# A change to a kernel

A Trainium2 kernel in raw Bass. Each change is traced through the code before it is run; then its result is given, and at the end why.

## The inputs

From the reference program:

~~~python
D_MODEL = 1024
BATCH = 1
SEQ = 2048
DEPTH = 1
DEC_BATCH = 8
DEC_SEQ = 8
PAST_LEN = 16384
PAGE_SIZE = 128
MIX_WIDTH = D_MODEL
POOL_WIDTH = MIX_WIDTH // 2
SSM_WIDTH = MIX_WIDTH - POOL_WIDTH
POOL_WINDOWS = (2, 4, 8, 16)
N_POOL_GROUPS = len(POOL_WINDOWS)
POOL_GROUP = POOL_WIDTH // N_POOL_GROUPS
POOL_BUF = max(POOL_WINDOWS) - 1
SSM_GROUP = 16
N_SSM_GROUPS = SSM_WIDTH // SSM_GROUP
SSM_STATE = 64
DT_MIN = 1e-3
DT_MAX = 1e-1
N_EXPERT_GROUPS = 4
EXPERTS_PER_GROUP = 4
N_EXPERTS = N_EXPERT_GROUPS * EXPERTS_PER_GROUP
EXPERT_TOP_K = 2
EXPERT_HIDDEN = 256
N_MOD = 6
EPS = 1e-6
kernel_name = 'hybrid_pool_s5_hmoe_adaln_step'
~~~

The reference program's inputs, by name, type and shape:

~~~text
x_prompt: float32 [1, 2048, 1024]
x_sample: float32 [8, 8, 1024]
c_prompt: float32 [1, 1024]
c_sample: float32 [8, 1024]
state_pool: float32 [1, 8, 15, 512]
state_ssm_re: float32 [1, 8, 32, 64]
state_ssm_im: float32 [1, 8, 32, 64]
w_ada: float32 [1, 1024, 6144]
b_ada: float32 [1, 6144]
norm1_g: float32 [1, 1024]
w_in: float32 [1, 1024, 1024]
pool_w: float32 [1, 4, 128, 128]
pool_scale: float32 [1, 512]
ssm_a_re: float32 [1, 32, 64]
ssm_a_im: float32 [1, 32, 64]
ssm_log_dt: float32 [1, 32]
ssm_b_re: float32 [1, 32, 64, 16]
ssm_b_im: float32 [1, 32, 64, 16]
ssm_c_re: float32 [1, 32, 16, 64]
ssm_c_im: float32 [1, 32, 16, 64]
ssm_d: float32 [1, 32, 16]
glu_w: float32 [1, 512, 512]
glu_b: float32 [1, 512]
w_out: float32 [1, 1024, 1024]
norm2_g: float32 [1, 1024]
router_w1: float32 [1, 1024, 4]
router_b1: float32 [1, 4]
router_w2: float32 [1, 4, 1024, 4]
router_b2: float32 [1, 4, 4]
exp_w_gate: float32 [1, 16, 1024, 256]
exp_w_up: float32 [1, 16, 1024, 256]
exp_w_down: float32 [1, 16, 256, 1024]
final_norm_g: float32 [1024]
~~~

## The kernel

This version passes the check below. Parts that the changes do not touch are left out, as marked.

~~~python
from contextlib import ExitStack
import numpy as np
import concourse.bass as bass
from concourse import mybir
F32 = mybir.dt.float32
F32R = mybir.dt.float32r
I32 = mybir.dt.int32
ALU = mybir.AluOpType
ACT = mybir.ActivationFunctionType
AX_X = mybir.AxisListType.X
P = 128
D = 1024
KD = D // P
HALF = D // 2
QH = HALF // P
TP = 2048
NSEQ = 8
LSEQ = 8
TS = NSEQ * LSEQ
TOK = TP + TS
ROWS = NSEQ + 1
BLK = 512
NBLK = TP // BLK
TPB = BLK // P
STEP = 8
NCH = TOK // STEP
PCH = TP // STEP
G = 32
GH = 16
NS = 64
PAIRS = G // 2
# ... lines 32 to 35 left out
FH = 256
NT = (TOK + P - 1) // P
EPS = 1e-6
MAXT = (2 * TOK + NE * (P - 1)) // P // 2 * 2
class Chain:
    def __init__(self, eng, sem):
        self.eng, self.sem, self.base, self.n = eng, sem, 0, 0
    def link(self, ins):
        self.n += 1
        ins.then_inc(self.sem, 1)
        self.eng.wait_ge(self.sem, self.base + self.n)
class Core:
# ... lines 48 to 54 left out
    def sem(self, name):
        self.own.append(self.nc.alloc_semaphore(name=name))
        return self.own[-1]
# ... lines 58 to 67 left out
def adaln_first(k, a, s1, w_hi, w_lo, xraw, A1, B1):
    nc = k.nc
    k.stage = "adaln_first"
    with ExitStack() as st:
# ... lines 72 to 80 left out
        c_in, small_in, silu_done, ct_ps, ada_mm, ada_row, modt_ps, modt_sb, w1_hi, w1_lo, ident_ok = [
            k.sem(n) for n in ("c_in", "small_in1", "silu_done", "ct_ps", "ada_mm", "ada_row", "modt_ps",
                               "modt_sb", "w1_hi", "w1_lo", "ident_ok")]
        raw_in = [k.sem(f"raw1_in{i}") for i in range(2)]
        NA = 2 * D // BLK
        with nc.Block() as block:
            @block.sync
            def _(sp):
# ... lines 89 to 95 left out
                for j in range(NA + 2):
# ... lines 97 to 99 left out
                    sp.dma_start(raw[:, j % 2], src).then_inc(raw_in[j % 2], 16)
# ... lines 101 to 109 left out
            def _(act):
                act.wait_ge(c_in, 32)
                act.activation(cs[:], c_sb[:], ACT.Silu).then_inc(silu_done, 1)
                for h in range(2):
                    act.wait_ge(raw_in[(NA + h) % 2], 16 * ((NA + h) // 2 + 1))
                    act.copy(w_hi[:, :, h * BLK:(h + 1) * BLK], raw[:, (NA + h) % 2]).then_inc(w1_hi, 1)
            @block.tensor
            def _(pe):
# ... lines 118 to 124 left out
                for j in range(NA):
                    pe.wait_ge(raw_in[j % 2], 16 * (j // 2 + 1))
# ... lines 127 to 138 left out
            def _(dve):
# ... lines 140 to 151 left out
                for h in range(2):
                    dve.wait_ge(w1_hi, h + 1)
                    dve.tensor_tensor(w_lo[:, :, h * BLK:(h + 1) * BLK], raw[:, (NA + h) % 2],
                                      w_hi[:, :, h * BLK:(h + 1) * BLK].bitcast(F32), ALU.subtract).then_inc(w1_lo, 1)
def in_projection(k, a, s1, w_hi, w_lo, xraw, A1, B1, u_pool, u_ssm):
    nc = k.nc
    k.stage = "in_projection"
    with ExitStack() as st:
# ... lines 160 to 168 left out
        sq_done, ms_done, rt_done, rstd_done, xn_done, t_done, hf_done, hi_done, lo_done, mm_done, u_evac = [
            k.sem(n) for n in ("sq_done", "ms_done", "rt_done", "rstd_done", "xn_done", "t_done", "hf_done",
                               "hi_done", "lo_done", "mm_done", "u_evac")]
        ust_out = [k.sem(f"ust_out{i}") for i in range(2)]
# ... lines 173 to 177 left out
        with nc.Block() as block:
            @block.sync
            def _(sp):
                for u in range(2):
                    sp.sem_inc(ust_out[u], 16)
                def stores(b, w):
                    for m in range(KD):
                        sp.wait_ge(u_evac, UE0 + 8 * b + m + 1)
                        sp.sem_inc(s1["store_go"], 1)
                        if m < QH:
                            dst = u_pool[m * P:(m + 1) * P, bass.ds(b * BLK, w)]
                            sp.dma_start(dst, ust[:, m % 2, 0:w]).then_inc(ust_out[m % 2], 16)
                        else:
                            c0 = NSEQ + b * (BLK // STEP) if w == BLK else 0
                            dst = u_ssm[(m - QH) * P:(m - QH + 1) * P, :, bass.ds(c0, w // STEP)]
                            sp.dma_start(dst, ust[:, m % 2, 0:w].rearrange("p (s c) -> p s c", s=STEP)
                                         ).then_inc(ust_out[m % 2], 16)
                with sp.Fori(0, NBLK - 1) as b:
                    row = sp.snap(b * BLK + BLK)
                    sp.wait_ge(xn_done, b + 1)
                    sp.dma_start(xraw[:], a["x_prompt"][0, bass.ds(row, BLK), :]
# ... lines 199 to 207 left out
            def _(act):
                act.sem_inc(u_evac, UE0)
# ... lines 210 to 218 left out
                def modulate(b, t, first=False):
                    act.wait_ge(t_done, 8 * b + t + 1)
                    if not (first and t < 2):
# ... lines 222 to 224 left out
                def evac(b, m, w):
                    act.wait_ge(mm_done, MM0 + 8 * b + m + 1)
                    act.wait_ge(ust_out[m % 2], 16 * (4 * b + m // 2) + 16)
                    if m < QH:
                        act.copy(ust[:, m % 2, 0:w], psM[:, m % 2, 0:w]).then_inc(u_evac, 1)
                    else:
                        act.copy(ust[:, m % 2, 0:w].rearrange("p (s c) -> p c s", s=STEP),
                                 psM[:, m % 2, 0:w].rearrange("p (c s) -> p c s", s=STEP)).then_inc(u_evac, 1)
                norm(0, P, TPB)
                for t in range(KD):
                    modulate(0, t, first=True)
# ... lines 236 to 249 left out
            def _(dve):
                def norm(b, rows, tiles, first=False):
# ... lines 252 to 258 left out
                    if not first:
# ... lines 260 to 264 left out
                def split(b, t, w, par):
                    dve.wait_ge(hf_done, 8 * b + t + 1)
                    hi = hT_hi[:, par, t, 0:w] if isinstance(par, int) else \
                        hT_hi[:, bass.ds(par, 1), t, 0:w].rearrange("p a n -> p (a n)")
                    lo = hT_lo[:, par, t, 0:w] if isinstance(par, int) else \
                        hT_lo[:, bass.ds(par, 1), t, 0:w].rearrange("p a n -> p (a n)")
                    dve.tensor_copy(hi, hf[:, t % 2, 0:w]).then_inc(hi_done, 1)
                    dve.wait_ge(hi_done, 8 * b + t + 1)
                    dve.tensor_tensor(lo, hf[:, t % 2, 0:w], hi.bitcast(F32), ALU.subtract).then_inc(lo_done, 1)
                norm(0, P, TPB, first=True)
                for t in range(KD):
                    split(0, t, BLK, 0)
                with dve.Fori(0, NBLK - 1) as b:
                    norm(b + 1, P, TPB)
                    dve.wait_ge(mm_done, MM0 + 8 * b)
                    for t in range(KD):
                        split(b + 1, t, BLK, (b + 1) & 1)
                norm(NBLK, TS, 1)
                dve.wait_ge(mm_done, MM0 + 8 * (NBLK - 1))
                for t in range(KD):
# ... lines 285 to 292 left out
                    split(NBLK, t, TS, NBLK % 2)
            @block.tensor
            def _(pe):
                pe.sem_inc(mm_done, MM0)
                def turn(b, t, rows, tiles, first=False):
                    if t == 0:
                        pe.wait_ge(xn_done, b + 1)
                    if not (first and t < 2):
# ... lines 301 to 305 left out
                def product(b, m, w, par):
# ... lines 307 to 309 left out
                    for t in range(KD):
                        r = [x[:, par, t, 0:w] if isinstance(par, int) else
                             x[:, bass.ds(par, 1), t, 0:w].rearrange("p a n -> p (a n)") for x in (hT_hi, hT_lo)]
                        mm = matmul3(pe, psM[:, m % 2, 0:w], w_hi[:, t, m * P:(m + 1) * P],
                                     w_lo[:, t, m * P:(m + 1) * P], r[0], r[1], t == 0, t == KD - 1)
                    mm.then_inc(mm_done, 1)
                for t in range(KD):
                    turn(0, t, P, TPB, first=True)
# ... lines 318 to 337 left out
ADA_W = 128
ADA_FIRST = 2 * D
ADA_N = (6 * D - ADA_FIRST) // ADA_W
ZP = BUF + TP
ZS = BUF + LSEQ
def mixers(k, a, o, mod_d, u_pool, u_ssm, mix_d, g_d):
    nc = k.nc
    k.stage = "mixers"
    with ExitStack() as st:
# ... lines 347 to 371 left out
        PW = k.sb(st, "PW", [P, 2, STEP + 1, PAIRS])
# ... lines 373 to 403 left out
        s = {n: k.sem(n) for n in names}
        raw_in = [k.sem(f"raw3_in{i}") for i in range(2)]
        mod_out = [k.sem(f"mod_out{i}") for i in range(2)]
        y_out = [k.sem(f"y_out{i}") for i in range(2)]
        p_out = [k.sem(f"p_out{i}") for i in range(2)]
        order = ["hist", "C", "h0", "np_s", "np_p", "tab"] + [f"VB{i}" for i in range(8)] + \
# ... lines 410 to 412 left out
        PB = [(j * BLK, BLK) for j in range(NBLK)] + [(TP, TS)]
        with nc.Block() as block:
            @block.sync
            def _(sp):
# ... lines 417 to 428 left out
                for q in range(QH):
                    sp.dma_start(zs[:, q, :, BUF:ZS], u_pool[q * P:(q + 1) * P, TP:TOK]
                                 .rearrange("p (b j) -> p b j", b=NSEQ)).then_inc(s["zs_in"], 16)
                sp.dma_start(zsrow, u_pool[:, TP:TOK].rearrange("(q p) j -> p q j", p=P)).then_inc(s["zt_in"], 16)
                sp.dma_start(ztail, u_pool[:, TP - BUF:TP].rearrange("(q p) j -> p q j", p=P)).then_inc(s["zt_in"], 16)
# ... lines 434 to 440 left out
                def ada_load(j, u):
                    c0 = sp.snap((j + u) * ADA_W + ADA_FIRST) if not isinstance(j, int) else (j + u) * ADA_W + ADA_FIRST
                    sp.wait_ge(s["ada2_mm"], j + u + 1)
                    sp.dma_start(raw[:, u], ada[:, :, bass.ds(c0, ADA_W)]).then_inc(raw_in[u], 16)
                    sp.dma_start(brow[:, u, :], a["b_ada"][:, bass.ds(c0, ADA_W)]).then_inc(raw_in[u], 16)
# ... lines 446 to 454 left out
            def _(pool):
# ... lines 456 to 462 left out
                for q, w in enumerate(WINDOWS):
                    if q:
                        pool.wait_ge(s["p_mm"], 5 * q)
                    pool.dma_start(z[:, 0, BUF:ZP], u_pool[q * P:(q + 1) * P, 0:TP]).then_inc(s["z_in"], 16)
# ... lines 467 to 486 left out
                    pool.tensor_tensor(zc[:, BUF:ZP], zc[:, BUF:ZP], z[:, 0, BUF:ZP], ALU.subtract).then_inc(s["pooled"], 1)
                    pool.tensor_tensor(pooled_s[:].rearrange("p (b j) -> p b j", b=NSEQ), sc[:, :, BUF:ZS],
                                       zs[:, q, :, BUF:ZS], ALU.subtract).then_inc(s["pooled"], 1)
            @block.tensor
            def _(pe):
                pe.sem_inc(s["ada2_mm"], 2)
# ... lines 493 to 499 left out
                def ada(j0, j1):
                    with pe.Fori(j0, j1 - 1, 2) as j:
                        for u in range(2):
                            pe.wait_ge(raw_in[u], 16 * j + 32)
# ... lines 504 to 509 left out
                def pooled_product(q):
# ... lines 511 to 513 left out
                    for j, (c0, w) in enumerate(PB):
# ... lines 515 to 517 left out
                        rhs = src[:, BUF + c0:BUF + c0 + w] if w == BLK else pooled_s[:]
# ... lines 519 to 527 left out
                for i in range(2):
                    for p in range(PAIRS):
                        c0 = (i * PAIRS + p) * GH
                        mm = pe.transpose(x[:, c0:c0 + GH], crow[:, i, p * P:(p + 1) * P], idt[0:GH, 0:GH])
# ... lines 532 to 547 left out
                x = slot("tab")
# ... lines 549 to 562 left out
                for f in range(8):
                    x = slot(f"KK{f}")
                    for j in range(4):
                        p, g2 = 4 * (f // 2) + j, f % 2
                        r = slice(NS * g2, NS * g2 + NS)
# ... lines 568 to 584 left out
                for g in range(G):
# ... lines 586 to 588 left out
                    r = slice(NS * g2, NS * g2 + NS)
# ... lines 590 to 602 left out
            def _(act):
                act.sem_inc(s["a_evac"], 2)
                for u in range(2):
                    act.sem_inc(mod_out[u], 16)
                def evac(n, out, rows=P, w=BLK, func=None, f=None):
# ... lines 608 to 612 left out
                    (act.activation(out, x, func) if func else act.copy(out, x)).then_inc(s["x_evac"], 1)
                def ada(j0, j1):
                    with act.Fori(j0, j1 - 1, 2) as j:
                        for u in range(2):
                            c0 = act.snap((j + u) * ADA_W + ADA_FIRST)
                            act.wait_ge(mod_out[u], 8 * j + 16)
                            act.wait_ge(s["ada2_mm"], j + u + 3)
                            act.copy(modrow[:, u, :], psA[0:ROWS, u, 0:ADA_W]).then_inc(s["a_evac"], 1)
                            act.wait_ge(s["a_evac"], j + u + 3)
                            act.dma_start(mod_d[:, bass.ds(c0, ADA_W)], modrow[:, u, :]).then_inc(mod_out[u], 16)
                def pooled_out(q):
                    for j, (c0, w) in enumerate(PB):
# ... lines 625 to 631 left out
                        act.dma_start(mix_d[q * P:(q + 1) * P, c0:c0 + w], pst[:, n % 2, 0:w]).then_inc(p_out[n % 2], 16)
# ... lines 633 to 638 left out
                evac("tab", sm[:, 0:3, :].rearrange("p a k -> p (a k)"), w=3 * PAIRS)
# ... lines 640 to 688 left out
            def _(dve):
                ch = Chain(dve, s["dve3"])
                tt, ts, stt = dve.tensor_tensor, dve.tensor_scalar, dve.scalar_tensor_tensor
                def exp(out, x, t, ti):
                    ch.link(ts(t[0], x, 1.0 / LN2, ROUND, ALU.mult, ALU.add))
                    ch.link(ts(t[0], t[0], ROUND, None, ALU.subtract))
# ... lines 695 to 713 left out
                dve.wait_ge(s["x_evac"], at["tab"] + 1)
# ... lines 715 to 718 left out
                ch.link(ts(S[11], S[11], ROUND, None, ALU.subtract))
# ... lines 720 to 730 left out
                R, I = (lambda j: PW[:, 0, j, :]), (lambda j: PW[:, 1, j, :])
                dve.memset(PW[:, 0, 0, :], 1.0)
                dve.memset(PW[:, 1, 0, :], 0.0)
                tt(R(1), S[5], S[10], ALU.mult)
                ch.link(tt(I(1), S[5], S[9], ALU.mult))
                def cmul(outr, outi, ar, ai, br, bi, t, neg_i=False):
# ... lines 737 to 740 left out
                    tt(outr, t[0], t[1], ALU.subtract)
                    if neg_i:
                        ch.link(stt(out=outi, in0=t[2], scalar=-1.0, in1=t[3], op0=ALU.mult, op1=ALU.subtract))
# ... lines 744 to 753 left out
                ch.link(ts(S[12], R(1), 1.0, None, ALU.subtract))
# ... lines 755 to 763 left out
                ch.link(tt(S[16], S[16], S[17], ALU.subtract))
# ... lines 765 to 771 left out
                for hp in range(2):
                    ks = slice(8 * hp, 8 * hp + 8)
# ... lines 774 to 781 left out
                dve.sem_inc(s["wb_ready"], 1)
                dve.wait_ge(s["x_evac"], at["C"] + 1)
                for hp in range(4):
                    ks = slice(4 * hp, 4 * hp + 4)
# ... lines 786 to 793 left out
                dve.sem_inc(s["cl_ready"], 1)
# ... lines 795 to 820 left out
                while m < PCH:
                    hm = min(m, 64)
                    for c0 in range(0, m, hm):
                        t4 = [vb[:, j * 1024:j * 1024 + PAIRS * hm].rearrange("p (k c) -> p k c", k=PAIRS) for j in range(4)]
                        bc = [S[20 + i].unsqueeze(2).broadcast_to([P, PAIRS, hm]) for i in range(2)]
                        cmul(E[:, 0, :, m + c0:m + c0 + hm], E[:, 1, :, m + c0:m + c0 + hm], E[:, 0, :, c0:c0 + hm],
                             E[:, 1, :, c0:c0 + hm], bc[0], bc[1], t4)
# ... lines 828 to 844 left out
                with dve.Fori(0, PAIRS - 1, 2) as p0:
                    ch.base, ch.n = p0 * (PER // 2) + n0, 0
                    hr, hi = [H[:, i, bass.ds(p0, 2), NSEQ + 1:NCH + 1] for i in range(2)]
                    er, ei = [E[:, i, bass.ds(p0, 2), :] for i in range(2)]
# ... lines 849 to 854 left out
                    ch.link(tt(hi, t[2], t[3], ALU.subtract))
                    for j in range(2):
                        rho = sm[:, 6, bass.ds(p0 + j, 1)].broadcast_to([P, PCH])
                        for i in range(2):
                            row = H[:, i, bass.ds(p0 + j, 1), NSEQ + 1:NCH + 1].rearrange("p a c -> p (a c)")
# ... lines 860 to 865 left out
                    tt(hr, t[0], t[1], ALU.subtract)
                    ch.link(tt(hi, t[2], t[3], ALU.add))
                    dve.sem_inc(s["h_ready"], 1)
                assert ch.n == PER
def glu(k, a, g_d, mix_d, wo_hi, wo_lo):
    nc = k.nc
    k.stage = "glu"
    CB = BLK // STEP
    with ExitStack() as st:
# ... lines 875 to 883 left out
        wraw = k.sb(st, "wraw", [P, 2, KD, BLK // 2])
        psG = k.ps(st, "psG", [P, 2, BLK])
        gw_in, gb_in, gw_h, gw_l, ghi, glo, g_mm, sg_done, mo_done, wo_h, wo_l = [
            k.sem(n) for n in ("gw_in", "gb_in", "gw_h", "gw_l", "ghi", "glo", "g_mm", "sg_done", "mo_done",
                               "wo_h", "wo_l")]
        g_in = [k.sem(f"g_in{i}") for i in range(2)]
        mo_out = [k.sem(f"mo_out{i}") for i in range(2)]
        wraw_in = [k.sem(f"wraw_in{i}") for i in range(2)]
        WP = D // (BLK // 2)
        with nc.Block() as block:
            def g_load(sp, b, u, w):
                c0 = b * CB + NSEQ if w == BLK else 0
                for q in range(QH):
                    sp.dma_start(gf[:, u, q, 0:w].rearrange("p (s c) -> p s c", s=STEP),
                                 g_d[q * P:(q + 1) * P, :, bass.ds(c0, w // STEP)]).then_inc(g_in[u], 16)
# ... lines 899 to 911 left out
            def _(pool):
                w = a["w_out"][0].rearrange("(k p) n -> p k n", p=P)
                for i in range(WP):
                    if i >= 2:
                        pool.wait_ge(wo_l, i - 1)
                    pool.dma_start(wraw[:, i % 2], w[:, :, i * BLK // 2:(i + 1) * BLK // 2]).then_inc(wraw_in[i % 2], 16)
# ... lines 918 to 924 left out
            def _(act):
                act.wait_ge(gw_in, 16)
                act.copy(gw_hi[:], gw[:]).then_inc(gw_h, 1)
                act.wait_ge(gb_in, 16)
                for b in range(NBLK + 1):
# ... lines 930 to 933 left out
                    act.copy(g_hi[:, u, :, 0:w], gf[:, u, :, 0:w]).then_inc(ghi, 1)
                    if b < WP:
                        act.wait_ge(wraw_in[b % 2], 16 * (b // 2 + 1))
                        act.copy(wo_hi[:, :, b * BLK // 2:(b + 1) * BLK // 2], wraw[:, b % 2]).then_inc(wo_h, 1)
# ... lines 938 to 948 left out
            def _(dve):
                dve.wait_ge(gw_h, 1)
                dve.tensor_tensor(gw_lo[:], gw[:], gw_hi[:].bitcast(F32), ALU.subtract).then_inc(gw_l, 1)
                for b in range(NBLK + 1):
                    u, w = b % 2, BLK if b < NBLK else TS
                    dve.wait_ge(ghi, b + 1)
                    dve.tensor_tensor(g_lo[:, u, :, 0:w], gf[:, u, :, 0:w], g_hi[:, u, :, 0:w].bitcast(F32),
                                      ALU.subtract).then_inc(glo, 1)
                    if b < WP:
                        dve.wait_ge(wo_h, b + 1)
                        c = slice(b * BLK // 2, (b + 1) * BLK // 2)
                        dve.tensor_tensor(wo_lo[:, :, c], wraw[:, b % 2], wo_hi[:, :, c].bitcast(F32), ALU.subtract
# ... lines 961 to 985 left out
def out_projection(k, a, mod_d, mix_d, x2_d, h2_d, wo_hi, wo_lo, lg):
# ... lines 987 to 989 left out
    with ExitStack() as st:
        mixf = k.sb(st, "mixf", [P, 2, KD, P])
# ... lines 992 to 1008 left out
        (rows_in, rw_in, a2_done, mhi, mlo, o_mm, o_tmp, x2_done, sq, ms, rt, rstd, h2_half, h2_done, h_t, h_ev, r_mm,
         lg_done, mz) = [k.sem("o_" + n) for n in (
            "rows_in", "rw_in", "a2_done", "mhi", "mlo", "mm", "tmp", "x2_done", "sq", "ms", "rt", "rstd",
            "h2_half", "h2_done", "h_t", "h_ev", "r_mm", "lg_done", "mz")]
        m_in = [k.sem(f"m_in{i}") for i in range(2)]
        xt_in = [k.sem(f"xt_in{i}") for i in range(2)]
        xt_out = [k.sem(f"xt_out{i}") for i in range(2)]
        h2_out = [k.sem(f"h2_out{i}") for i in range(2)]
        LAST = NT - 1
        mixv = mix_d.rearrange("(k p) n -> p k n", p=P)
        x_s = a["x_sample"].rearrange("b t d -> (b t) d")
        with nc.Block() as block:
            @block.sync
            def _(sp):
                for i, (dst, c0) in enumerate(((g1, 2 * D), (sh2, 3 * D), (a2, 4 * D))):
                    sp.dma_start(dst[:, 0, :], mod_d[0:1, c0:c0 + D].broadcast_to([P, D])).then_inc(rows_in, 16)
                    sp.dma_start(dst[0:TS, 1, :], mod_d[1:ROWS, c0:c0 + D].unsqueeze(1)
                                 .broadcast_to([NSEQ, LSEQ, D])).then_inc(rows_in, 16)
                sp.dma_start(n2[:], a["norm2_g"].broadcast_to([P, D])).then_inc(rows_in, 16)
                sp.dma_start(rw[:, :, 0:4], a["router_w1"][0].rearrange("(k p) n -> p k n", p=P)).then_inc(rw_in, 16)
                for g in range(4):
                    sp.dma_start(rw[:, :, 4 + 4 * g:8 + 4 * g], a["router_w2"][0, g].rearrange("(k p) n -> p k n", p=P)
                                 ).then_inc(rw_in, 16)
# ... lines 1032 to 1040 stand in the diff
                    sp.wait_ge(h2_done, t + 1)
# ... lines 1042 to 1059 stand in the diff
                for u in range(2):
                    sp.wait_ge(xt_out[u], 16 * ((NT + 1 - u) // 2))
                    sp.wait_ge(h2_out[u], 16 + 16 * ((NT + 1 - u) // 2))
            @block.scalar
            def _(act):
                def split_hi(t, u):
                    act.wait_ge(m_in[u], 8 * t + 16 - 8 * u)
                    if not isinstance(t, int) or t >= 1:
                        act.wait_ge(o_mm, t)
                    act.copy(m_hi[:, u], mixf[:, u]).then_inc(mhi, 1)
                def norm(t, u, rows):
                    act.wait_ge(x2_done, t + 1)
                    act.activation(junk[0:rows, :], xt[0:rows, u, :], ACT.Square,
                                   accum_out=ss[0:rows, u, 0:1]).then_inc(sq, 1)
                    act.wait_ge(ms, t + 1)
                    act.activation(ss[0:rows, u, 2:3], ss[0:rows, u, 1:2], ACT.Sqrt).then_inc(rt, 1)
                def turned(t, u, rows):
                    act.wait_ge(h_t, t + 1)
                    act.wait_ge(r_mm, t + 1)
# ... lines 1079 to 1093 stand in the diff
                turned(LAST, 0, TS)
            @block.vector
            def _(dve):
                tt = dve.tensor_tensor
                dve.wait_ge(rows_in, 16 * 7)
                for i, r in ((0, P), (1, TS)):
                    dve.scalar_tensor_tensor(out=a2[0:r, i, :], in0=a2[0:r, i, :], scalar=1.0, in1=n2[0:r, :],
                                             op0=ALU.add, op1=ALU.mult).then_inc(a2_done, 1)
                dve.wait_ge(rw_in, 16 * 7)
                dve.memset(lg[:, LAST, :], 0.0).then_inc(a2_done, 1)
                dve.wait_ge(a2_done, 3)
                def split_lo(t, u):
                    dve.wait_ge(mhi, t + 1)
                    tt(m_lo[:, u], mixf[:, u], m_hi[:, u].bitcast(F32), ALU.subtract).then_inc(mlo, 1)
                def tile(t, u, rows, kind):
                    dve.wait_ge(o_mm, t + 1 + 1)
                    dve.wait_ge(xt_in[u], 8 * t + 16 - 8 * u)
                    r = slice(0, rows)
                    tt(tmp[r, u, :], psO[r, u, :], g1[r, kind, :], ALU.mult).then_inc(o_tmp, 1)
                    dve.wait_ge(o_tmp, t + 1)
                    tt(xt[r, u, :], xt[r, u, :], tmp[r, u, :], ALU.add).then_inc(x2_done, 1)
                    dve.wait_ge(sq, t + 1)
                    dve.tensor_scalar(ss[r, u, 1:2], ss[r, u, 0:1], 1.0 / D, EPS, ALU.mult, ALU.add).then_inc(ms, 1)
                    dve.wait_ge(rt, t + 1)
                    dve.reciprocal(ss[r, u, 3:4], ss[r, u, 2:3]).then_inc(rstd, 1)
                    dve.wait_ge(rstd, t + 1)
                    dve.wait_ge(h2_out[u], 8 * t + 16 - 8 * u)
                    dve.scalar_tensor_tensor(out=tmp[r, u, :], in0=xt[r, u, :], scalar=ss[r, u, 3:4],
# ... lines 1122 to 1144 stand in the diff
                pe.sem_inc(r_mm, 1)
                pe.wait_ge(rw_in, 16 * 7)
                def product(t, u):
                    pe.wait_ge(mlo, t + 1)
                    if not isinstance(t, int) or t >= 2:
                        pe.wait_ge(o_tmp, t - 1)
                    for n in range(2):
                        for q in range(KD):
                            c = slice(n * BLK, (n + 1) * BLK)
                            mm = matmul3(pe, psO[:, u, c], m_hi[:, u, q, :], m_lo[:, u, q, :], wo_hi[:, q, c],
                                         wo_lo[:, q, c], q == 0, q == KD - 1)
                    mm.then_inc(o_mm, 1)
                def route(t, u, rows):
# ... lines 1158 to 1163 left out
                    if not isinstance(t, int) or t >= 1:
# ... lines 1165 to 1171 left out
                with pe.Fori(1, LAST - 2, 2) as t:
# ... lines 1173 to 1176 left out
                product(LAST, 0)
                route(LAST - 1, 1, P)
                route(LAST, 0, TS)
NCOL = 52
def routing(k, lg, R):
    nc = k.nc
    k.stage = "routing"
    with ExitStack() as st:
# ... lines 1185 to 1229 left out
        c, con, ex_done, choices, rank_mm, slots_ready, slot_mm, mx = [k.sem("r_" + n) for n in (
            "chain", "con", "ex_done", "choices", "rank_mm", "slots_ready", "slot_mm", "mx")]
        with nc.Block() as block:
# ... lines 1233 to 1247 left out
            def _(dve):
# ... lines 1249 to 1268 left out
                dve.tensor_tensor(key[:], g4, b4(m1[:]), ALU.subtract).then_inc(mx, 1)
# ... lines 1270 to 1281 left out
                dve.tensor_tensor(v[:, 1, :], v[:, 1, :], v[:, 0, :], ALU.subtract).then_inc(mx, 1)
# ... lines 1283 to 1309 left out
                tt(st_f[:], end_f, n_f[:], ALU.subtract)
# ... lines 1311 to 1316 left out
                cp(R.pos[:], posf[:])
                ts(col_i[:], R.pos[:], 7, None, ALU.arith_shift_right)
                ts(row_i[:], R.pos[:], P - 1, None, ALU.bitwise_and)
# ... lines 1320 to 1328 left out
                ts(R.tab[0:1, 0:1], t_i[:], 1, 1, ALU.arith_shift_right, ALU.logical_shift_left)
                cp(tl_f[:], R.tab[0:1, 0:1])
                ts(tl_f[:], tl_f[:], -1.0, float(MAXT + 1), ALU.mult, ALU.add)
                cp(R.tab[0:1, 1 + 2 * NCOL:], tl_f[:])
# ... lines 1333 to 1338 left out
                cp(R.tab[0:1, 1:1 + 2 * NCOL], tf[:].rearrange("p a n -> p (a n)"))
                dve.wait_ge(slot_mm, 1)
                cp(R.idx[:], psS[:, 0:NCOL])
                cp(R.gate[:], psS[:, NCOL:2 * NCOL])
# ... lines 1343 to 1354 left out
def experts(k, a, h2_d, o_d, R):
    nc = k.nc
    k.stage = "experts"
    FQ = FH // P
    with ExitStack() as st:
        wraw = k.sb(st, "we_raw", [P, 2, KD, 2 * FH])
        draw = k.sb(st, "wd_raw", [P, 2, FQ, D])
        w_hi = k.sb(st, "we_hi", [P, 2, KD, 2 * FH], F32R)
        w_lo = k.sb(st, "we_lo", [P, 2, KD, 2 * FH], F32R)
        d_hi = k.sb(st, "wd_hi", [P, 2, FQ, D], F32R)
        d_lo = k.sb(st, "wd_lo", [P, 2, FQ, D], F32R)
        xg = k.sb(st, "xg", [P, 2, D])
        x_hi = k.sb(st, "x_hi", [P, 2, KD, P], F32R)
        x_lo = k.sb(st, "x_lo", [P, 2, KD, P], F32R)
        sg = k.sb(st, "sg_e", [P, FH])
        hid = k.sb(st, "hid", [P, 2, FH])
        t_hi = k.sb(st, "hT_hi", [P, FQ, P], F32R)
        t_lo = k.sb(st, "hT_lo", [P, FQ, P], F32R)
        osb = k.sb(st, "o_sb", [P, 2, D])
        ic = k.sb(st, "idx_col", [P, 2, 1], I32)
        psG = k.ps(st, "psGU", [P, 2, 2 * FH])
# ... lines 1376 to 1386 stand in the diff
        def last_tile(eng):
# ... lines 1388 to 1411 stand in the diff
                    sp.dma_start(o_d[bass.ds(sp.snap(t * P), P), :], h2_d[0:P, :]).then_inc(fill, 16)
                left = sp.value_load(R.tab[0:1, 1 + 2 * NCOL:], min_val=1, max_val=MAXT + 2)
                sp.wait_ge(fill, left * 16)
                sp.sem_inc(ends, 1)
            @block.gpsimd
            def _(pool):
                last = last_tile(pool)
                def gather(t, u):
                    if not isinstance(t, int):
                        pool.wait_ge(xt_ps, t - 1)
                    pool.tensor_copy(ic[:, u, :], R.idx[:, bass.ds(t, 1)]).then_inc(ic_ok, 1)
                    pool.wait_ge(ic_ok, t + 1)
                    pool.sem_inc(fence, 1)
                    pool.indirect_dma_start(xg[:, u, :], None, h2_d, bass.IndirectOffsetOnAxis(ic[:, u, :], 0)
                                            ).then_inc(xg_in[u], 16)
                gather(0, 0)
                gather(1, 1)
                with pool.Fori(2, last + 1, 2) as t:
                    for d in range(2):
                        gather(t + d, d)
            @block.scalar
            def _(act):
# ... lines 1434 to 1447 stand in the diff
                def silu(t, u):
                    act.wait_ge(gu_mm, t + 1)
                    if not isinstance(t, int):
                        act.wait_ge(hid_ok, t)
                    act.activation(sg[:], psG[:, u, 0:FH], ACT.Silu).then_inc(sg_ok, 1)
                def hidden_hi(t):
                    act.wait_ge(ht_ps, t + 1)
                    if not isinstance(t, int):
                        act.wait_ge(d_mm, t)
                    act.copy(t_hi[:], psH[:].rearrange("p (k n) -> p k n", k=FQ)).then_inc(hthi, 1)
                def out(t, u):
                    act.wait_ge(d_mm, t + 1)
                    act.wait_ge(o_out[u], 8 * t + 16 - 8 * u)
                    act.copy(osb[:, u, 0:BLK], psD[:, 0:BLK]).then_inc(oev_a, 1)
# ... lines 1462 to 1472 stand in the diff
                        s = t + d
                        silu(s, u)
# ... lines 1475 to 1483 stand in the diff
                act.wait_ge(o_out[1], last * 8 + 16)
                act.sem_inc(ends, 1)
# ... lines 1486 to 1499 stand in the diff
                                      ALU.subtract).then_inc(xlo, 1)
                def hidden(t, u):
                    dve.wait_ge(sg_ok, t + 1)
                    dve.scalar_tensor_tensor(out=hid[:, u, :], in0=sg[:], scalar=R.gate[:, bass.ds(t, 1)],
                                             in1=psG[:, u, FH:2 * FH], op0=ALU.mult, op1=ALU.mult
                                             ).then_inc(hid_ok, 1)
                def hidden_lo(t):
                    dve.wait_ge(hthi, t + 1)
                    dve.tensor_tensor(t_lo[:], psH[:].rearrange("p (k n) -> p k n", k=FQ), t_hi[:].bitcast(F32),
                                      ALU.subtract).then_inc(htlo, 1)
                def out(t, u):
# ... lines 1511 to 1521 stand in the diff
                        s = t + d
                        hidden(s, u)
# ... lines 1524 to 1532 stand in the diff
            def _(pe):
                last = last_tile(pe)
                def turn(t, u):
                    pe.wait_ge(xg_in[u], 8 * t + 16 - 8 * u)
                    if not isinstance(t, int) or t >= 1:
                        pe.wait_ge(xlo, t)
                    for q in range(KD):
                        mm = pe.transpose(psX[:, q * P:(q + 1) * P], xg[:, u, q * P:(q + 1) * P], k.ident[:])
# ... lines 1541 to 1547 stand in the diff
                    for q in range(KD):
                        mm = matmul3(pe, psG[:, u, :], x_hi[:, u, q, :], x_lo[:, u, q, :],
                                     w_hi[:, w, q, :].rearrange("p a n -> p (a n)"),
                                     w_lo[:, w, q, :].rearrange("p a n -> p (a n)"), q == 0, q == KD - 1)
                    mm.then_inc(gu_mm, 1)
                def turn_hidden(t, u):
                    pe.wait_ge(hid_ok, t + 1)
                    if not isinstance(t, int):
                        pe.wait_ge(htlo, t)
                    for q in range(FQ):
                        mm = pe.transpose(psH[:, q * P:(q + 1) * P], hid[:, u, q * P:(q + 1) * P], k.ident[:])
# ... lines 1559 to 1564 stand in the diff
                        pe.wait_ge(oev_v, t)
                    for c in range(2):
                        for q in range(FQ):
                            cs = slice(c * BLK, (c + 1) * BLK)
                            mm = matmul3(pe, psD[:, cs], t_hi[:, q, :], t_lo[:, q, :],
                                         d_hi[:, w, q, cs].rearrange("p a n -> p (a n)"),
                                         d_lo[:, w, q, cs].rearrange("p a n -> p (a n)"), q == 0, q == FQ - 1)
                    mm.then_inc(d_mm, 1)
                turn(0, 0)
                gate_up(0, 0, 0)
                turn(1, 1)
                with pe.Fori(1, last + 1, 2) as t:
                    for d in range(2):
                        u = 1 - d
                        s = t + d
                        gate_up(s, u, expert_of(pe, s))
                        turn_hidden(s - 1, 1 - u)
                        turn(s + 1, 1 - u)
                        down(s - 1, expert_of(pe, s - 1))
                turn_hidden(last, 0)
                down(last, expert_of(pe, last))
def combine(k, a, o, x2_d, o_d, mod_d, pos):
    nc = k.nc
    k.stage = "combine"
    LAST = NT - 1
    NB = 4
    with ExitStack() as st:
# ... lines 1592 to 1599 left out
        rows_in, sum1, gated, x3, sq, ms, rt, y_done, rstd = [k.sem("c_" + n) for n in (
            "rows_in", "sum1", "gated", "x3", "sq", "ms", "rt", "y_done", "rstd")]
        x_in = [k.sem(f"cx_in{i}") for i in range(NB)]
        r_in = [k.sem(f"cr_in{i}") for i in range(NB)]
        y_out = [k.sem(f"fin_out{i}") for i in range(NB)]
        with nc.Block() as block:
            @block.sync
            def _(sp):
# ... lines 1608 to 1612 left out
                for t in range(NT + NB):
                    if t < NT:
                        u, rows = t % NB, P if t < LAST else TS
# ... lines 1616 to 1619 left out
                    if s >= 0:
                        sp.wait_ge(y_done, s + 1)
                        u, rows = s % NB, P if s < LAST else TS
                        dst = o["y_prompt"][0, s * P:(s + 1) * P, :] if s < LAST else y_s
# ... lines 1624 to 1627 left out
            def _(pool):
                for t in range(NT):
                    u, rows = t % NB, P if t < LAST else TS
                    if t >= NB:
                        pool.wait_ge(sum1, t - NB + 1)
                    for i, r in enumerate((r1, r2)):
                        pool.indirect_dma_start(r[0:rows, u, :], None, o_d,
                                                bass.IndirectOffsetOnAxis(pos[0:rows, t, i:i + 1], 0)
                                                ).then_inc(r_in[u], 16)
            @block.scalar
            def _(act):
                for t in range(NT):
                    u, rows = t % NB, P if t < LAST else TS
# ... lines 1641 to 1646 left out
            def _(dve):
                dve.wait_ge(rows_in, 48)
                tt = dve.tensor_tensor
                def add(t):
                    u, kind, r = t % NB, int(t == LAST), slice(0, P if t < LAST else TS)
# ... lines 1652 to 1661 left out
                def scale(t):
                    u, r = t % NB, slice(0, P if t < LAST else TS)
# ... lines 1664 to 1675 left out
class Routed:
    def __init__(self, k, st):
        self.pos = k.sb(st, "pos", [P, NT, 2], I32)
        self.tab = k.sb(st, "tab", [1, 2 + 2 * NCOL], I32)
        self.idx = k.sb(st, "idx", [P, NCOL], I32)
        self.gate = k.sb(st, "gate", [P, NCOL])
def hybrid_step(nc, a, o):
    with ExitStack() as s0:
# ... lines 1684 to 1686 left out
        u_pool = k.dram("u_pool", [HALF, TOK])
        u_ssm = k.dram("u_ssm", [HALF, STEP, NCH])
        mod_d = k.dram("mod_d", [ROWS, 6 * D])
        mix_d = k.dram("mix_d", [D, TOK])
        g_d = k.dram("g_d", [HALF, STEP, NCH])
        x2_d = k.dram("x2_d", [TOK, D])
        h2_d = k.dram("h2_d", [TOK, D])
        o_d = k.dram("o_d", [(MAXT + 2) * P, D])
        s1 = {n: k.sem(n) for n in ("x_in", "ct_sb", "hs", "store_go")}
        with ExitStack() as st:
            w_hi = k.sb(st, "w_hi", [P, KD, D], F32R)
            w_lo = k.sb(st, "w_lo", [P, KD, D], F32R)
# ... lines 1699 to 1701 left out
            adaln_first(k, a, s1, w_hi, w_lo, xraw, A1, B1)
            in_projection(k, a, s1, w_hi, w_lo, xraw, A1, B1, u_pool, u_ssm)
# ... lines 1704 to 1706 left out
        R = Routed(k, s0)
# ... lines 1708 to 1713 left out
        routing(k, lg, R)
        experts(k, a, h2_d, o_d, R)
        combine(k, a, o, x2_d, o_d, mod_d, R.pos)
_OUTS = [("y_prompt", (1, TP, D)), ("y_sample", (NSEQ, LSEQ, D)), ("pool_p", (1, 1, BUF, HALF)),
# ... lines 1718 to 1730 left out
~~~

## The check

Each version is built for the chip and then run in the instruction-level simulator with its race detector on. The run must end, and the outputs must be finite and agree with the reference within bounds. A version can fail by a data race, a semaphore race, a deadlock, NaN or inf, wrong values, a read of memory that it has not written, or a refusal by the build. The simulator fills memory that was never written with NaN and refuses most reads of bytes that still belong to an earlier tile.

## Change 1, to the kernel above

~~~diff
--- before.py
+++ after.py
@@ -1032,9 +1032,11 @@
                 sp.dma_start(rb[:, 0:4], a["router_b1"].broadcast_to([P, 4])).then_inc(rw_in, 16)
                 sp.dma_start(rb[:, 4:NR], a["router_b2"].rearrange("a g e -> a (g e)").broadcast_to([P, NE])
                              ).then_inc(rw_in, 16)
-                def load(t, u):
+                def load_mix(t, u):
                     c0 = t * P if isinstance(t, int) else sp.snap(t * P)
                     sp.dma_start(mixf[:, u], mixv[:, :, bass.ds(c0, P)]).then_inc(m_in[u], 16)
+                def load_x(t, u):
+                    c0 = t * P if isinstance(t, int) else sp.snap(t * P)
                     sp.dma_start(xt[:, u, :], a["x_prompt"][0, bass.ds(c0, P), :]).then_inc(xt_in[u], 16)
                 def store(t, u, rows):
                     c0 = t * P if isinstance(t, int) else sp.snap(t * P)
@@ -1042,18 +1044,19 @@
                     sp.dma_start(x2_d[bass.ds(c0, rows), :], xt[0:rows, u, :]).then_inc(xt_out[u], 16)
                     sp.dma_start(h2_d[bass.ds(c0, rows), :], h2[0:rows, u, :]).then_inc(h2_out[u], 16)
                 for u in range(2):
-                    load(u, u)
+                    load_mix(u, u)
+                    load_x(u, u)
                 with sp.Fori(0, LAST - 3, 2) as t:
                     for u in range(2):
+                        sp.wait_ge(mlo, t + u + 1)
+                        load_mix(t + u + 2, u)
                         store(t + u, u, P)
                         sp.wait_ge(xt_out[u], 8 * t + 16)
-                        sp.wait_ge(mlo, t + u + 1)
-                        load(t + u + 2, u)
+                        load_x(t + u + 2, u)
+                sp.wait_ge(mz, 1)
+                sp.dma_start(mixf[:, 0, :, 0:TS], mixv[:, :, TP:TOK]).then_inc(m_in[0], 16)
                 store(LAST - 2, 0, P)
                 sp.wait_ge(xt_out[0], 16 * (LAST // 2))
-                sp.wait_ge(mlo, LAST - 1)
-                sp.wait_ge(mz, 1)
-                sp.dma_start(mixf[:, 0, :, 0:TS], mixv[:, :, TP:TOK]).then_inc(m_in[0], 16)
                 sp.dma_start(xt[0:TS, 0, :], x_s).then_inc(xt_in[0], 16)
                 store(LAST - 1, 1, P)
                 store(LAST, 0, TS)
@@ -1079,15 +1082,15 @@
                     act.copy(h2T[:, :, 0:rows], psH[:].rearrange("p (k n) -> p k n", k=KD)[:, :, 0:rows]
                              ).then_inc(h_ev, 1)
                 split_hi(0, 0)
+                split_hi(1, 1)
                 with act.Fori(0, LAST - 3, 2) as t:
                     for u in range(2):
-                        split_hi(t + u + 1, 1 - u)
                         norm(t + u, u, P)
+                        split_hi(t + u + 2, u)
                         turned(t + u, u, P)
-                split_hi(LAST - 1, 1)
                 norm(LAST - 2, 0, P)
+                split_hi(LAST, 0)
                 turned(LAST - 2, 0, P)
-                split_hi(LAST, 0)
                 norm(LAST - 1, 1, P)
                 turned(LAST - 1, 1, P)
                 norm(LAST, 0, TS)
@@ -1122,23 +1125,29 @@
                                              in1=a2[r, kind, :], op0=ALU.mult, op1=ALU.mult).then_inc(h2_half, 1)
                     dve.wait_ge(h2_half, t + 1)
                     tt(h2[r, u, :], tmp[r, u, :], sh2[r, kind, :], ALU.add).then_inc(h2_done, 1)
+                def logits(t, rows):
+                    r = slice(0, rows)
                     dve.wait_ge(r_mm, t + 1 + 1)
                     tt(lg[r, bass.ds(t, 1), :].rearrange("p a n -> p (a n)") if not isinstance(t, int) else lg[r, t, :],
                        psR[r, :], rb[r, :], ALU.add).then_inc(lg_done, 1)
                 for u in range(2):
                     dve.sem_inc(h2_out[u], 16)
                 split_lo(0, 0)
+                split_lo(1, 1)
                 with dve.Fori(0, LAST - 3, 2) as t:
                     for u in range(2):
-                        split_lo(t + u + 1, 1 - u)
                         tile(t + u, u, P, 0)
-                split_lo(LAST - 1, 1)
+                        split_lo(t + u + 2, u)
+                        logits(t + u, P)
                 dve.wait_ge(mlo, LAST - 1)
                 dve.memset(mixf[:, 0, :, TS:P], 0.0).then_inc(mz, 1)
                 tile(LAST - 2, 0, P, 0)
                 split_lo(LAST, 0)
+                logits(LAST - 2, P)
                 tile(LAST - 1, 1, P, 0)
+                logits(LAST - 1, P)
                 tile(LAST, 0, TS, 1)
+                logits(LAST, TS)
             @block.tensor
             def _(pe):
                 pe.sem_inc(o_mm, 1)
@@ -1376,11 +1385,12 @@
         psX = k.ps(st, "psX", [P, D])
         psH = k.ps(st, "psHT", [P, FQ * P])
         psD = k.ps(st, "psD", [P, D])
-        (raw_ok, whi, wlo, ic_ok, fence, xt_ps, xhi, xlo, gu_mm, sg_ok, hid_ok, ht_ps, hthi, htlo, d_mm, oev_a,
+        (raw_ok, whi, wlo, draw_ok, dhi, dlo, ic_ok, fence, xt_ps, xhi, xlo, gu_mm, sg_ok, hid_ok, ht_ps, hthi, htlo, d_mm, oev_a,
          oev_v, fill, ends) = [k.sem("e_" + n) for n in (
-            "raw_ok", "whi", "wlo", "ic_ok", "fence", "xt_ps", "xhi", "xlo", "gu_mm", "sg_ok", "hid_ok", "ht_ps",
+            "raw_ok", "whi", "wlo", "draw_ok", "dhi", "dlo", "ic_ok", "fence", "xt_ps", "xhi", "xlo", "gu_mm", "sg_ok", "hid_ok", "ht_ps",
             "hthi", "htlo", "d_mm", "oev_a", "oev_v", "fill", "ends")]
         raw_in = [k.sem(f"we_in{i}") for i in range(2)]
+        draw_in = [k.sem(f"wd_in{i}") for i in range(2)]
         xg_in = [k.sem(f"xg_in{i}") for i in range(2)]
         o_out = [k.sem(f"o_out{i}") for i in range(2)]
         FIRST = 1 + NCOL
@@ -1388,24 +1398,31 @@
             return eng.value_load(R.tab[0:1, 0:1], min_val=NE, max_val=MAXT)
         def expert_of(eng, t):
             return eng.value_load(R.tab[0:1, bass.ds(t + 1, 1)], min_val=0, max_val=NE - 1)
+        def first_of(eng, t):
+            return eng.value_load(R.tab[0:1, bass.ds(t + FIRST, 1)], min_val=0, max_val=1)
         with nc.Block() as block:
             @block.sync
             def _(sp):
                 def load(e):
                     u = e % 2
+                    if e >= 2:
+                        sp.wait_ge(wlo, 2 * (e - 1))
                     sp.dma_start(wraw[:, u, :, 0:FH], a["exp_w_gate"][0, e].rearrange("(k p) f -> p k f", p=P)
                                  ).then_inc(raw_in[u], 16)
                     sp.dma_start(wraw[:, u, :, FH:2 * FH], a["exp_w_up"][0, e].rearrange("(k p) f -> p k f", p=P)
                                  ).then_inc(raw_in[u], 16)
+                    if e >= 2:
+                        sp.wait_ge(dlo, e - 1)
                     sp.dma_start(draw[:, u], a["exp_w_down"][0, e].rearrange("(k p) d -> p k d", p=P)
-                                 ).then_inc(raw_in[u], 16)
+                                 ).then_inc(draw_in[u], 16)
                 load(0)
                 load(1)
                 for e in range(NE):
-                    sp.wait_ge(raw_in[e % 2], 48 * (e // 2 + 1))
+                    sp.wait_ge(raw_in[e % 2], 32 * (e // 2 + 1))
                     sp.sem_inc(raw_ok, 1)
+                    sp.wait_ge(draw_in[e % 2], 16 * (e // 2 + 1))
+                    sp.sem_inc(draw_ok, 1)
                     if e + 2 < NE:
-                        sp.wait_ge(wlo, e + 1)
                         load(e + 2)
                 n = last_tile(sp) + 1
                 with sp.Fori(n, MAXT + 2, 1) as t:
@@ -1434,14 +1451,16 @@
                 last = last_tile(act)
                 for u in range(2):
                     act.sem_inc(o_out[u], 16)
-                def split(e):
-                    if isinstance(e, int):
-                        u = slice(e % 2, e % 2 + 1)
-                    else:
-                        u = bass.ds(act.snap(e & 1), 1)
+                def split_gu(e):
+                    u = slice(e % 2, e % 2 + 1) if isinstance(e, int) else bass.ds(act.snap(e & 1), 1)
                     act.wait_ge(raw_ok, e + 1)
-                    act.copy(w_hi[:, u], wraw[:, u])
-                    act.copy(d_hi[:, u], draw[:, u]).then_inc(whi, 1)
+                    for h in range(2):
+                        q = slice(h * KD // 2, (h + 1) * KD // 2)
+                        act.copy(w_hi[:, u, q, :], wraw[:, u, q, :]).then_inc(whi, 1)
+                def split_d(e):
+                    u = slice(e % 2, e % 2 + 1) if isinstance(e, int) else bass.ds(act.snap(e & 1), 1)
+                    act.wait_ge(draw_ok, e + 1)
+                    act.copy(d_hi[:, u], draw[:, u]).then_inc(dhi, 1)
                 def x_hi_of(t, u):
                     act.wait_ge(xt_ps, t + 1)
                     act.copy(x_hi[:, u], psX[:].rearrange("p (k n) -> p k n", k=KD)).then_inc(xhi, 1)
@@ -1462,11 +1481,15 @@
                     act.wait_ge(oev_a, t + 1)
                     act.wait_ge(oev_v, t + 1)
                     act.dma_start(o_d[bass.ds(act.snap(t * P), P), :], osb[:, u, :]).then_inc(o_out[u], 16)
-                split(0)
                 x_hi_of(0, 0)
+                split_gu(0)
+                split_d(0)
+                split_gu(1)
                 silu(0, 0)
                 x_hi_of(1, 1)
-                split(1)
+                split_d(1)
+                with act.If(first_of(act, 1) > 0):
+                    split_gu(expert_of(act, 1) + 1)
                 with act.Fori(1, last + 1, 2) as t:
                     for d in range(2):
                         u = 1 - d
@@ -1475,9 +1498,10 @@
                         hidden_hi(s - 1)
                         x_hi_of(s + 1, 1 - u)
                         out(s - 1, 1 - u)
-                        first = act.value_load(R.tab[0:1, bass.ds(s + FIRST, 1)], min_val=0, max_val=1)
-                        with act.If(first > 0):
-                            split(expert_of(act, s) + 1)
+                        with act.If(first_of(act, s) > 0):
+                            split_d(expert_of(act, s) + 1)
+                        with act.If(first_of(act, s + 1) > 0):
+                            split_gu(expert_of(act, s + 1) + 1)
                 hidden_hi(last)
                 out(last, 0)
                 act.wait_ge(o_out[0], last * 8 + 32)
@@ -1486,14 +1510,17 @@
             @block.vector
             def _(dve):
                 last = last_tile(dve)
-                def split(e):
-                    if isinstance(e, int):
-                        u = slice(e % 2, e % 2 + 1)
-                    else:
-                        u = bass.ds(dve.snap(e & 1), 1)
-                    dve.wait_ge(whi, e + 1)
-                    dve.tensor_tensor(w_lo[:, u], wraw[:, u], w_hi[:, u].bitcast(F32), ALU.subtract)
-                    dve.tensor_tensor(d_lo[:, u], draw[:, u], d_hi[:, u].bitcast(F32), ALU.subtract).then_inc(wlo, 1)
+                def split_gu(e):
+                    u = slice(e % 2, e % 2 + 1) if isinstance(e, int) else bass.ds(dve.snap(e & 1), 1)
+                    for h in range(2):
+                        q = slice(h * KD // 2, (h + 1) * KD // 2)
+                        dve.wait_ge(whi, 2 * e + (h + 1))
+                        dve.tensor_tensor(w_lo[:, u, q, :], wraw[:, u, q, :], w_hi[:, u, q, :].bitcast(F32),
+                                          ALU.subtract).then_inc(wlo, 1)
+                def split_d(e):
+                    u = slice(e % 2, e % 2 + 1) if isinstance(e, int) else bass.ds(dve.snap(e & 1), 1)
+                    dve.wait_ge(dhi, e + 1)
+                    dve.tensor_tensor(d_lo[:, u], draw[:, u], d_hi[:, u].bitcast(F32), ALU.subtract).then_inc(dlo, 1)
                 def x_lo_of(t, u):
                     dve.wait_ge(xhi, t + 1)
                     dve.tensor_tensor(x_lo[:, u], psX[:].rearrange("p (k n) -> p k n", k=KD), x_hi[:, u].bitcast(F32),
@@ -1511,11 +1538,15 @@
                     dve.wait_ge(d_mm, t + 1)
                     dve.wait_ge(o_out[u], 8 * t + 16 - 8 * u)
                     dve.tensor_copy(osb[:, u, BLK:D], psD[:, BLK:D]).then_inc(oev_v, 1)
-                split(0)
                 x_lo_of(0, 0)
+                split_gu(0)
+                split_d(0)
+                split_gu(1)
                 hidden(0, 0)
                 x_lo_of(1, 1)
-                split(1)
+                split_d(1)
+                with dve.If(first_of(dve, 1) > 0):
+                    split_gu(expert_of(dve, 1) + 1)
                 with dve.Fori(1, last + 1, 2) as t:
                     for d in range(2):
                         u = 1 - d
@@ -1524,9 +1555,10 @@
                         hidden_lo(s - 1)
                         x_lo_of(s + 1, 1 - u)
                         out(s - 1, 1 - u)
-                        first = dve.value_load(R.tab[0:1, bass.ds(s + FIRST, 1)], min_val=0, max_val=1)
-                        with dve.If(first > 0):
-                            split(expert_of(dve, s) + 1)
+                        with dve.If(first_of(dve, s) > 0):
+                            split_d(expert_of(dve, s) + 1)
+                        with dve.If(first_of(dve, s + 1) > 0):
+                            split_gu(expert_of(dve, s + 1) + 1)
                 hidden_lo(last)
                 out(last, 0)
             @block.tensor
@@ -1541,7 +1573,7 @@
                     mm.then_inc(xt_ps, 1)
                 def gate_up(t, u, e):
                     w = slice(e, e + 1) if isinstance(e, int) else bass.ds(pe.snap(e & 1), 1)
-                    pe.wait_ge(wlo, e + 1)
+                    pe.wait_ge(wlo, 2 * e + 2)
                     pe.wait_ge(xlo, t + 1)
                     if not isinstance(t, int) :
                         pe.wait_ge(hid_ok, t - 1)
@@ -1559,6 +1591,7 @@
                     mm.then_inc(ht_ps, 1)
                 def down(t, e):
                     w = slice(e, e + 1) if isinstance(e, int) else bass.ds(pe.snap(e & 1), 1)
+                    pe.wait_ge(dlo, e + 1)
                     pe.wait_ge(htlo, t + 1)
                     if not isinstance(t, int):
                         pe.wait_ge(oev_a, t)
~~~

### Trace

1. The diff, in order.
- `out_projection`, sync: `load` becomes `load_mix` (mixf, m_in) and `load_x` (xt, xt_in). The mix load moves ahead of `store`, and the tail DMA waits on mz alone.
- Scalar: `split_hi(1, 1)` moves to the prologue, and the loop splits tile t+u+2 between `norm` and `turned`.
- Vector: `logits` leaves `tile`, and `split_lo(t+u+2, u)` goes between them.
- `experts`, semaphores: draw_ok, dhi, dlo, draw_in[2] are new.
- Sync: `load` carries waits on wlo and dlo, with raw_in counting 32 and draw_in counting 16.
- Scalar and vector: `split` becomes `split_gu` (two halves, whi/wlo two per expert) and `split_d` (dhi/dlo), in a new order with a look-ahead to first_of(s+1).
- Tensor: `gate_up` waits wlo at 2e+2, `down` waits dlo at e+1.

2. Constants. TOK is 2112, NT 17, LAST 16. `dve.Fori(0, NBLK - 1)` runs blocks 1 to 3 before an explicit NBLK, so the end is exclusive. `Fori(0, LAST - 3, 2)` gives t = 0, 2, ..., 12: tiles 0 to 13, loads and splits of tiles 2 to 15.

3. Does the earlier `load_mix` overwrite mixf under a reader? Tile 2 goes to slot 0 after mlo >= 1. mlo 1 comes from `split_lo(0, 0)`, which waited mhi 1, so both readers are done. Middle, t=6, u=1: mlo >= 8 covers tile 7, then tile 9 loads. Last, t=12, u=1: mlo >= 14 covers tile 13, then tile 15 loads. m_in waits for tile s are 8s+16-8u: tile 2 gives 32, tile 3 gives 32, tile 15 gives 128 (eight loads). A second load on one m_in is issued only after the scalar engine has passed the preceding wait, so no count can mix. Closed.

4. xt: `load_x(t+u+2, u)` still follows `store` and `xt_out[u] >= 8t+16`; at t=0 both slots need 16. `store` waits h2_done, after every reader of xt on the vector queue. Closed by `sp.wait_ge(xt_out[u], 8 * t + 16)`.

5. m_hi and m_lo two ahead. `split_hi(s)` waits o_mm >= s; with the initial increment of 1 that means products 0 to s-2 are complete, exactly the last user of slot s%2. For s=1 the initial 1 suffices; for s=16, product 14 is complete. m_lo is covered through mhi. No overwrite.

6. Can the new order lock? Vector: lo0, lo1, tile0, lo2, logits0, tile1, lo3, logits1. Scalar: hi0, hi1, norm0, hi2, turned0, norm1, hi3. hi2 needs m_in[0] at 32 (load gated by mlo 1) and o_mm 2 (product 0); neither depends on turned0. lo2 needs mhi 3, then logits0 needs r_mm 2 from route(0), which rests on h2_done 1 and turned0. Both precede or are independent of logits0. The tensor loop body is left out, but the old vector order required route(t) without needing `split_lo(t+2)`, and the new one supplies both splits no later relative to r_mm. tile1's sq follows turned0, whose h_t belongs to route(0), supplied after tile0. No cycle.

7. psR: is it rewritten before `logits(t)` reads it? The omitted wait in `route` could rest on lg_done t+1 or on h2_done t+2. lg_done t+1 comes with `logits(t)` itself, and h2_done t+2 still follows `logits(t)` in the vector queue, since `tile(t+1)` comes after it, in the loop and in the tail alike. Either guard holds.

8. Tail. Vector waits mlo 15, so `split_lo(14)` is finished, and memsets columns TS:P of slot 0. Sync waits mz, then writes columns 0:TS. mz implies mlo 15, so the dropped mlo wait is carried. `split_hi(16)` waits m_in[0] >= 144, nine loads (0, 2, ..., 16), which orders both DMA and memset. The memset precedes `tile(14)` on the vector queue, so sync reaching mz before `store(14)` waits on nothing circular.

9. `experts` loads. For e=2: wlo >= 2, dlo >= 1, expert 0 split. For e=15: wlo >= 28 and dlo >= 14, expert 13 split, same slot. raw_in: two DMAs, 32 per use; draw_in 16. The Trainium skill says that with two DMAs in flight on one semaphore a wait for a smaller count can pass before the first has fully landed; 32(e//2+1) is the full total, and the next pair is issued after that wait.

10. Does sync block a split that it itself waits for? raw_ok for expert E follows `load(E+1)`, which needs wlo 2E and dlo E, so split_d(E-1) must precede split_gu(E). Prologue: gu0, d0, gu1, d1, then gu2 if tile 1 is a first. In trip s, split_d(expert(s)+1) precedes split_gu(expert(s+1)+1). When consecutive tiles are both firsts, d(E+1) comes in trip s and gu(E+2) after it in the same trip. The order holds everywhere.

11. Write-after-read on w_hi. If tile s+1 is first of E, split_gu(E+1) in trip s reuses the slot of E-1, whose last use is gate_up(s). `silu(s)` waited gu_mm >= s+1; w_lo follows whi. In the prologue `silu(0)` covers slot 0. For d_hi, split_d(E+1) in trip s follows `out(s-1)`, which waited d_mm >= s; down(s-1) was the last use of E-1. Covered.

12. Counts: vector waits whi at 2e+1 and 2e+2, two increments each expert; gate_up waits 2e+2 on wlo. split_gu(E) is issued at the latest in trip s-2 for a first tile s of E (or in the prologue), so gate_up(s) is not starved. Down(0) needs dlo 1, down(1) at most dlo 2, both from the prologue. Moving `x_hi_of(0)` ahead needs only turn(0), which waits on the gather. No lock.

13. first_of(last+1) is a new read. With last at most 48, the index is at most 49+53 = 102, inside tab's 106 columns, and in the range 53 to 104 written by the copy from tf. Is the flag zero there? last is the tile count rounded down to even, so last+1 lies at or past the count. The lines that form the flag are left out. The passing code already reads a padding column when the count is even, and a set flag would there have asked for an extra expert; nothing printed makes last+1 differ. A set flag would give a hang on raw_ok; this is the residual doubt. More value loads and snaps also use more registers; the Trainium skill does not give a register count.

14. Operands: the half splits are contiguous SBUF slices, [P, 1, 4, 512], on scalar and vector; halves 0:4 and 4:8 are disjoint and both written before gate_up. Five more semaphores are allocated against the 256 on the core, of which some are reserved, and the total cannot be formed.

15. Weighing: no fault is found. The riskiest access is the early overwrite of w_hi in trip s, closed by `act.wait_ge(gu_mm, t + 1)` in `silu`; the doubts left are the unseen flag at last+1 and builder limits. The forecast is a pass.

Verdict before the run: it passes the check (chance of passing: 86 in 100).

### Result

The version passed the check.

## Why change 1 passed

A near version deadlocked:

~~~text
DeadlockException: Deadlock detected!
simulate(): machine quiescent with 18 timeline(s) still parked — deadlock:
  core 0 I-5052: parked on SemWait { wait: SyncWait { sync_type: semaphore, id: 157, ant_name: Some("e_dlo"), wait_mode: sem_ge_imm, wait_value: Some(1), wait_reg: None }, receive_overhead_ns: 0 }
  core 0 I-5295: parked on SemWait { wait: SyncWait { sync_type: semaphore, id: 152, ant_name: Some("e_raw_ok"), wait_mode: sem_ge_imm, wait_value: Some(2), wait_reg: None }, receive_overhead_ns: 8 }
[cut]
~~~

From that version to this one:

~~~diff
--- before.py
+++ after.py
@@ -1484,8 +1484,8 @@
                 x_hi_of(0, 0)
                 split_gu(0)
+                split_d(0)
                 split_gu(1)
                 silu(0, 0)
                 x_hi_of(1, 1)
-                split_d(0)
                 split_d(1)
                 with act.If(first_of(act, 1) > 0):
@@ -1541,8 +1541,8 @@
                 x_lo_of(0, 0)
                 split_gu(0)
+                split_d(0)
                 split_gu(1)
                 hidden(0, 0)
                 x_lo_of(1, 1)
-                split_d(0)
                 split_d(1)
                 with dve.If(first_of(dve, 1) > 0):
~~~

The change is most fragile in the prologue order on the scalar and vector queues. `load(2)` runs on the sync queue before the `raw_ok` increment for expert 1, and it now contains `sp.wait_ge(dlo, e - 1)`, so it needs `dlo` at 1. Only vector's `split_d(0)` raises `dlo` to 1, after scalar's `split_d(0)` has raised `dhi`. In turn, `split_gu(1)` waits for `raw_ok` at 2. Both queues must therefore place `split_d(0)` before `split_gu(1)`, as this version does.

The near version placed `split_d(0)` after `split_gu(1)` on both queues. Its message shows a wait for `e_dlo` at 1 (I-5052), likely sync's in `load(2)`, and one for `e_raw_ok` at 2 (I-5295), likely scalar's in `split_gu(1)`. Each needs what stands behind the other.

In the loop, `split_d(expert_of(act, s) + 1)` stands before `split_gu(expert_of(act, s + 1) + 1)`, so the same order continues. The rule comes from the code: the `raw_ok` increment for expert E follows the wait for `dlo` at E, for E from 1 to `NE - 2`. The message confirms it for E = 1.

Overwriting the gate/up slot early is separately closed by `act.wait_ge(gu_mm, t + 1)` in `silu`.

On a chip. No chip run of this version is shown, and a pass in the simulator leaves that open.

The trace in hindsight. The forecast was right. Step 10 decided it: `load(E+1)` needs `wlo` at 2E and `dlo` at E, so `split_d(E-1)` must precede `split_gu(E)`. For E = 1 this is exactly the order that the near version broke. Step 15 named the `w_hi` overwrite as the riskiest access, while the near run shows the prologue order to be the fragile place; step 10 had closed it.

Step 6 rested partly on the left-out tensor loop, step 7 on an unseen wait in `route`, and step 13 on unseen lines that form the flag. The pass settles, for the checked input, that the read at last+1 causes no hang, and that the build accepts the added loads and semaphores.

To carry over. When a load helper gains a wait on the consumer's progress and stands before the increment that announces the next buffer, write out which split each announcement needs. Then check that every consumer queue issues that split before it waits for the announcement, prologue included.
